# A change to a kernel

A Trainium2 kernel in raw Bass. Each change is traced through the code before it is run; then its result is given, and at the end why.

## The inputs

From the reference program:

~~~python
D_MODEL = 1024
BATCH = 1
SEQ = 512
DEPTH = 2
A_HEADS = 4
A_DK = 64
A_DV = 64
B_HEADS = 8
B_GROUPS = 2
B_HPG = B_HEADS // B_GROUPS
B_DH = 64
C_HEADS = 4
C_DH = 64
MIX_WIDTH = A_HEADS * A_DV + B_HEADS * B_DH + C_HEADS * C_DH
D_FF = 4 * D_MODEL
ROPE_THETA = 500000.0
ROT_DIM = B_DH // 4
EPS = 1e-6
NEG_BIG = -1e30
POS_BIG = 1e30
TINY = 1e-30
HGRN_CHUNK = 64
CMP_BLOCK = 32
CMP_STRIDE = 16
CMP_HIDDEN = 128
SEL_BLOCK = 64
SEL_TOPK = 16
WINDOW = 512
NSA_QBLOCK = 64
FOX_QBLOCK = 128
IN_SPLIT = (
    A_HEADS * A_DK, A_HEADS * A_DK, A_HEADS * A_DV, A_HEADS * A_DV,
    B_HEADS * B_DH,
    B_GROUPS * B_DH, B_GROUPS * B_DH,
    B_GROUPS * B_DH, B_GROUPS * B_DH,
    B_GROUPS * B_DH, B_GROUPS * B_DH,
    3 * B_HEADS,
    C_HEADS * C_DH, C_HEADS * C_DH, C_HEADS * C_DH, C_HEADS,
)
IN_WIDTH = sum(IN_SPLIT)
GRID_W = 64
Q_BLOCK = 128
A_HEAD_DIM = 64
A_ROT = A_HEAD_DIM // 4
A_Q = A_HEADS * 2 * A_HEAD_DIM
A_K = A_HEADS * 2 * A_HEAD_DIM
B_NOPE = 64
def setup_inputs(seed=0):
    out = dict(first_inputs(seed))
    for name, value in second_inputs(seed + 1).items():
        if name != "x":
            out[name + "_2"] = value
    return out
def setup_inputs(seed=0):
    import zlib
    import numpy as np
    out = dict(_drawn_inputs(seed))
    spreads = {}
    factors = {'hgrn_lb_logits': 2.873,
     'hgrn_onorm_g': 4.092,
     'nsa_qn_g': 8.0,
     'nsa_kn_g': 8.0,
     'nsa_cmp_pos': 5.445,
     'fox_qn_g': 5.579,
     'fox_kn_g': 6.067,
     'fox_fb': 27.41,
     'even_lam_q1_2': 7.242,
     'even_lam_k1_2': 8.0,
     'even_lam_q2_2': 8.0,
     'even_lam_k2_2': 6.391,
     'even_subln_g_2': 33.202,
     'even_q_norm_g_2': 8.0,
     'even_w_uq_2': 2.927,
     'even_kv_norm_g_2': 8.0,
     'odd_rel_bias_2': 43.86,
     'b_router_group_2': 6.918,
     'b_router_expert_2': 20.98}
    for name, (base, spread) in spreads.items():
        noise = np.random.default_rng([zlib.crc32(name.encode()), seed]).standard_normal(out[name].shape)
        drawn = base * np.exp(spread * noise) if base else spread * noise
        out[name] = jnp.asarray(drawn.astype(out[name].dtype))
    for name, factor in factors.items():
        out[name] = (out[name] * factor).astype(out[name].dtype)
    return out
~~~

## The kernel

This version passes the check below. Parts that the changes do not touch are left out, as marked.

~~~python
import math
from contextlib import ExitStack
# ... lines 3 to 8 stand in the diff
AX = mybir.AxisListType
ADD, SUB, MUL, MAX, MIN = ALU.add, ALU.subtract, ALU.mult, ALU.max, ALU.min
NEG = -1e30
TINY = 1e-30
# ... lines 13 to 24 left out
NCONST = _o
def constants():
    import numpy as np
    c = np.zeros((128, NCONST), np.float32)
    def at(name):
# ... lines 30 to 56 left out
    tok = 2 * (128 * np.arange(4)[None, :, None] + p[:, None, None]) + np.arange(2)[None, None, :]
# ... lines 58 to 65 left out
    def __init__(self, handle):
        self.h, self.n = handle, 0
    def add(self, k):
        self.n += k
        return (self, self.n)
class Queue:
    def __init__(self, prog, name, chained):
        self.prog, self.name, self.chained = prog, name, chained
        self.sem = prog.sem("q_" + name)
        self.eng = {"pe": prog.nc.tensor, "dve": prog.nc.vector, "act": prog.nc.scalar,
                    "pool": prog.nc.gpsimd, "sp": prog.nc.sync}[name]
        self.seen = {}
    def wait(self, *deps):
        for sem, value in flat(deps):
            if self.seen.get(sem, 0) < value:
                self.seen[sem] = value
                self.eng.wait_ge(sem.h, value)
    def __call__(self, fn, *deps, chain=None):
        chain = self.chained if chain is None else chain
        self.wait(deps, self.last() if chain else ())
        tok = self.sem.add(1)
        fn(self.eng).then_inc(self.sem.h, 1)
        return tok
    def last(self):
        return (self.sem, self.sem.n)
    def dma(self, sem, fn, *deps):
        self.wait(deps)
        tok = sem.add(16)
        fn(self.eng).then_inc(sem.h, 16)
# ... lines 95 to 103 left out
class Ring:
    def __init__(self, bufs, free=()):
        self.bufs = bufs
        self.free = [free for _ in bufs]
        self.held = [False] * len(bufs)
        self.at = 0
    def take(self):
        for _ in self.bufs:
            i = self.at
            self.at = (self.at + 1) % len(self.bufs)
            if not self.held[i]:
                self.held[i] = True
                return i, self.bufs[i], self.free[i]
        raise RuntimeError("all held")
    def give(self, i, *toks):
        self.held[i] = False
        self.free[i] = toks
# ... lines 121 to 143 left out
class Program:
    def __init__(self, nc, ctx, A, out):
        self.nc, self.ctx, self.A, self.out = nc, ctx, A, out
        self.nsem = 0
        self.T = Queue(self, "pe", False)
        self.V = Queue(self, "dve", True)
        self.C = Queue(self, "act", True)
# ... lines 151 to 157 stand in the diff
                     ("idx", "w", "row", "gath", "turn", "xt", "up", "sig", "v", "down", "y", "out")}
        self.top = 0
    def sem(self, name):
        self.nsem += 1
        return Sem(self.ctx.enter_context(self.nc.semaphore(f"{name}_{self.nsem}")))
# ... lines 163 to 168 stand in the diff
        assert self.top <= self.total, self.top
        return o
    def now(self):
        return (self.T.last(), self.V.last(), self.C.last(), self.G.last())
    def mm(self, out, pairs, *deps, start=True, stop=True, skip=False):
        def fn(e):
            n = len(pairs)
            for i, (a, b) in enumerate(pairs):
                r = e.matmul(out, a, b, start=(start and i == 0), stop=(stop and i == n - 1),
                             skip_group_check=skip)
            return r
        return self.T(fn, *deps)
    def tr(self, items, *deps):
        ident = self.ident
        def fn(e):
            for o, i in items:
                k = i.shape[0]
                r = e.transpose(o, i, ident[0:k, 0:k])
            return r
        return self.T(fn, *deps)
    def tt(self, out, a, b, op, *deps, q=None, **kw):
        return (q or self.V)(lambda e: e.tensor_tensor(out, a, b, op), *deps, **kw)
    def ts(self, out, a, s1, s2, op0, op1=None, *deps, q=None, **kw):
        if op1 is None:
            return (q or self.V)(lambda e: e.tensor_scalar(out, a, s1, None, op0), *deps, **kw)
        return (q or self.V)(lambda e: e.tensor_scalar(out, a, s1, s2, op0, op1), *deps, **kw)
    def stt(self, out, a, s, b, op0, op1, *deps, **kw):
        return self.V(lambda e: e.scalar_tensor_tensor(out, a, s, b, op0, op1), *deps, **kw)
    def act(self, out, a, f, *deps, chain=None, **kw):
        return self.C(lambda e: e.activation(out, a, f, **kw), *deps, chain=chain)
    def red(self, out, a, op, *deps, negate=False, chain=None):
        return self.V(lambda e: e.tensor_reduce(out, a, AX.X, op, negate=negate), *deps, chain=chain)
    def rec(self, out, a, *deps):
        return self.V(lambda e: e.reciprocal(out, a), *deps)
# ... lines 203 to 206 left out
    def copy(self, out, a, *deps, **kw):
        return self.V(lambda e: e.tensor_copy(out, a), *deps, **kw)
# ... lines 209 to 220 left out
    def wissue(self, slot, deps):
        if self.wnext >= len(self.chunks):
            return
        i = self.wnext
        self.wnext += 1
        if slot not in self.wsem:
            self.wsem[slot] = self.sem("w")
        for fn in self.chunks[i](self.m(slot, 4096)):
            tok = self.Y.dma(self.wsem[slot], fn, *deps)
        self.wready[i] = (slot, tok)
    def wtake(self):
        slot, tok = self.wready[self.wuse]
        self.wuse += 1
        return slot, self.m(slot, 4096), tok
    def wgive(self, slot, *deps, keep=True):
        if keep:
            self.wissue(slot, deps)
def dram_chunk(src, k, cols, parts=128):
    c0, n = cols
    def make(buf):
        dst = buf[0:parts, 0:k * n].rearrange("p (k n) -> p k n", k=k)
        s = src[:, c0:c0 + n].rearrange("(k p) n -> p k n", p=parts)
        return [lambda e: e.dma_start(dst, s)]
    return make
def bc(ap, axis, n):
    a = ap.unsqueeze(axis)
    sh = list(a.shape)
    sh[axis] = n
    return a.broadcast_to(sh)
def weight_chunks(A):
    out = []
    for l in range(2):
        w = A["w_in"][l]
        out.append(dram_chunk(w, 8, (0, 512)))
        for c in range(512, 3100, 512):
            out.append(dram_chunk(w, 8, (c, min(512, 3100 - c))))
        for which in range(2):
# ... lines 258 to 268 stand in the diff
    def mla(buf):
        a = buf[:, 0:1536].rearrange("p (k n) -> p k n", k=2)
        return [lambda e: e.dma_start(a, A["even_w_uq_2"][0].rearrange("(k p) n -> p k n", p=128)),
                lambda e: e.dma_start(buf[:, 1536:2560], A["even_w_ukv_2"][0])]
    out.append(mla)
    for n in range(2):
        out.append(dram_chunk(A["even_w_o_2"][0], 8, (512 * n, 512)))
# ... lines 276 to 287 left out
def build(nc, A, out):
    ctx = ExitStack()
    with ctx:
        P = Program(nc, ctx, A, out)
# ... lines 292 to 296 left out
        finish(P)
def setup(P):
    A = P.A
# ... lines 300 to 306 stand in the diff
        return P.m(co + o, w)
    P.ident = const("ident")
    P.cmask, P.utri, P.ustr, P.ones = const("mask"), const("utri"), const("ustr"), const("ones")
    P.hm = const("hm").rearrange("p (l n) -> p l n", l=8)
    P.rope = const("rope").rearrange("p (t n) -> p t n", t=4)
    P.ropec = const("ropec")
    P.cmadd = const("cmadd").rearrange("p (t n) -> p t n", t=4)
    P.cmmul = const("cmmul").rearrange("p (t n) -> p t n", t=4)
    P.tokid = const("tokid")
    sm = P.alloc(1120)
    P.g = []
    n = 0
    def take(w):
        nonlocal n
        n += w
        return P.m(sm + n - w, w)
    pairs = [(P.m(co, NCONST), A["c_main"])]
    P.lg = take(4).rearrange("p (j l) -> p j l", j=2)
# ... lines 325 to 336 left out
    P.small = take(160)
    P.lbw = take(24)
    P.eps = take(4)
    assert n <= 1120
    xs = P.sem("x")
    for t in range(4):
        P.xload = P.Y.dma(xs, (lambda t: lambda e: e.dma_start(P.X[:, t, :], A["x"][0, 128 * t:128 * t + 128, :]))(t))
    P.cload = P.load(pairs)
    P.wstart(weight_chunks(A), P.slots)
    P.V(lambda e: e.memset(P.eps[:, 0:1], 0.0))
    P.L0 = P.top
    P.jA = P.m(P.L0, 0 + 512)
    P.V.wait(P.cload, P.xload)
    P.C.wait(P.cload, P.xload, P.V.last())
    P.T.wait(P.cload, P.xload)
# ... lines 352 to 355 left out
    t = P.tt(w, P.lg, bc(mx, 2, 2), SUB)
    t = P.act(w, w, ACT.Exp, t)
    P.red(mx, w, ADD, t)
    P.rec(mx, mx)
    P.tt(w, w, bc(mx, 2, 2), MUL)
    P.lb = P.lbw[:, 8:12].rearrange("p (l j) -> p l j", l=2)
    P.tt(P.lb[:, 0, :], w[:, :, 0], w[:, :, 0], SUB)
    P.tt(P.lb[:, 1, :], w[:, :, 0], w[:, :, 1], ADD)
# ... lines 364 to 372 stand in the diff
            ss = P.small[:, t:t + 1]
            P.act(xn, P.X[:, t, :], ACT.Square, fr, P.V.last(), accum_out=ss)
            r = P.rsqrt(ss, 1.0 / D, 1e-6, P.C.last())
# ... lines 376 to 407 stand in the diff
        self.P, self.n = P, 0
    def __call__(self, out, a, *deps):
        self.n += 1
        if self.n % 2:
            return self.P.act(out, a, ACT.Copy, *deps, chain=False)
        return self.P.copy(out, a, *deps, chain=False)
def head_norm(P, x, n, d, gain, scratch, *deps):
    sq = scratch[:, 0:n * d].rearrange("p (n d) -> p n d", n=n)
# ... lines 416 to 435 left out
def mark(P, name):
    pass
class Rings:
    def __init__(self, P, o, deps):
        def ring(n):
            nonlocal o
            r = Ring([P.m(o + 512 * i, 512) for i in range(n)], deps)
            o += 512 * n
            return r
        self.S, self.E, self.T, self.M = ring(3), ring(4), ring(3), ring(2)
        self.sc = 0
    SIZE = 12 * 512
def softmax_rows(P, R, qk, nk, mask, sums, negm, ready):
    b, bank, bf = P.banks.take()
    s = bank[:, 0:nk]
    tk = P.mm(s, qk, bf, ready)
    ei, eb, ef = R.E.take()
    if mask is not None:
        m, mdeps = mask
        si, sb, sf = R.S.take()
        v = P.V(lambda e: e.tensor_tensor_reduce(sb[:, 0:nk], s, m, -1.0, 3e38, ADD, MIN, negm), tk, sf, mdeps,
                chain=False)
# ... lines 458 to 465 left out
def turn_and_apply(P, R, ev, ei, eb, x, nk, vf, out, odeps, start, dv):
    n = nk // 128
    b, bank, bf = P.banks.take()
    tk = P.tr([(bank[:, 128 * i:128 * i + 128], eb[:, 128 * i:128 * i + 128]) for i in range(n)], x, bf)
    R.E.give(ei, tk)
    ti, tb, tf = R.T.take()
# ... lines 472 to 474 left out
    tk = P.mm(out, [(tb[:, 128 * i:128 * i + 128], vf(i)) for i in range(n)], c, odeps, start=start, skip=True)
    R.T.give(ti, tk)
    yield tk
def first_layer(P, l):
    A, g = P.A, P.g[l]
    ev = Evac(P)
    base = P.L0
    PJo = base
    PJ = P.m(PJo, 4 * 2588).rearrange("p (t n) -> p t n", t=4)
    MIXo = PJo + 4 * 2588
# ... lines 485 to 584 stand in the diff
    flat_ = lambda a: a.rearrange("p j n -> p (j n)")
    P.copy(flat_(Pf), flat_(Ff))
    P.V(lambda e: e.memset(flat_(Sf), 1.0))
    acc = [P.banks.take() for _ in range(2)]
    first = [True, True]
    scratch_o = W + 8 * 1024
    AR = Ring([P.m(scratch_o + 512 * i, 512) for i in range(3)], P.now())
    used = ()
    def pv(h, items, c, last):
        b, bank, bf = acc[h // 2]
        def fn(e):
            for i, (a, s, t) in enumerate(items):
                o = bank[:, (h % 2) * 256 + 64 * t:(h % 2) * 256 + 64 * t + 64]
                r = e.matmul(o, a, PJ[:, s, 64 * h:64 * h + 64], start=(first[h // 2] and i == 0),
                             stop=(last and i == len(items) - 1), skip_group_check=True)
            return r
# ... lines 601 to 609 left out
    def unit(q, k, h, lev, qk_ready):
        rows = slice(64 * (h % 2), 64 * (h % 2) + 64)
        j = h // 2
        b, bank, bf = P.banks.take()
        ai, ab, af = AR.take()
        if lev < 8:
            def fn(e):
                for t in range(4):
                    s = slice(128 * t, 128 * t + 128)
                    r = e.matmul(bank[:, s], k[rows, j, s], q[rows, j, s], start=True, stop=True)
                return r
# ... lines 621 to 626 left out
            def fn(e):
                for i, (s, t) in enumerate(((0, 1), (2, 3))):
                    r = e.matmul(bank[:, 128 * i:128 * i + 128], k[rows, j, 128 * s:128 * s + 128],
                                 q[rows, j, 128 * t:128 * t + 128], start=True, stop=True)
                return r
# ... lines 632 to 636 left out
            def fn(e):
                for s in range(2):
                    r = e.matmul(bank[:, 256 * s:256 * s + 256], k[rows, j, 128 * s:128 * s + 128],
                                 q[rows, j, 256:512], start=True, stop=True)
                return r
# ... lines 642 to 647 left out
        tk = pv(h, items, c, lev == 9)
# ... lines 649 to 651 left out
        ready = P.now()
# ... lines 653 to 672 left out
    ph = P.now()
# ... lines 674 to 678 left out
    G = P.m(W + 2048, 1024).rearrange("p (t n) -> p t n", t=4)
# ... lines 680 to 688 left out
    ev = Evac(P)
    ph = P.now()
    R = Rings(P, W, ph)
# ... lines 692 to 705 left out
        b, bank, bf = P.banks.take()
# ... lines 707 to 711 left out
        tk = P.tr([(v[:, i, :], qc[:, 128 * i:128 * i + 128]) for i in range(4)]
                  + [(bank2[:, 128 * i:128 * i + 128], PJ[:, t, c_:c_ + 128]) for i, c_ in enumerate((1280, 1536))],
                  c, bf, bf2)
# ... lines 715 to 741 left out
        b, bank, bf = P.banks.take()
        tk = P.tr([(bank[0:64, 0:32], pr)], pl, bf)
# ... lines 744 to 751 left out
        slot, buf, wt = P.wtake()
        w1 = buf[0:64, :].rearrange("p (l n) -> p l n", l=32)
        b, bank, bf = P.banks.take()
        ho = bank[:, 0:62].rearrange("p (g n) -> p g n", g=2)
        tk = P.mm(ho, [(w1[:, i, :], TG[:, :, i:i + 16 * 30 + 1:16]) for i in range(32)], wt, tg, bf)
        b2, bank2, bf2 = P.banks.take()
        tk2 = P.mm(bank2[:, 0:1], [(w1[:, i, :], pos[:, which, i:i + 1]) for i in range(32)], e, bf2)
# ... lines 759 to 773 left out
            def fn(e, bank=bank):
                for gg in range(2):
                    r = e.matmul(bank[0:31, 64 * gg:64 * gg + 64], hv[:, gg, 0:31], w2[:, 0, :], start=True, stop=True)
                return r
# ... lines 778 to 797 left out
            def fn(e, bank=bank):
                for gg in range(2):
                    r = e.matmul(bank[:, 64 * gg:64 * gg + 64], hr[:, gg].rearrange("p i n -> p (i n)"), w2[:, 1, :],
                                 start=True, stop=True)
                return r
# ... lines 803 to 810 left out
    SUM = P.m(H0 + 1600, 192)
# ... lines 812 to 828 left out
            def fn(e):
                for h in range(4):
                    rows = slice(64 * gg, 64 * gg + 64)
                    r = e.matmul(v[:, h, 0:31], QT[rows, h, 128 * t:128 * t + 128], KC[rows, 0:31],
                                 start=True, stop=True)
                return r
# ... lines 835 to 846 left out
        b, bank, bf = P.banks.take()
        tk = P.tr([(bank[:, 128 * i:128 * i + 128], eb[:, 128 * i:128 * i + 128]) for i in range(2)], x, bf)
        R.E.give(ei, tk)
        ti, tb, tf = R.T.take()
# ... lines 851 to 853 left out
        b, bank, bf = P.banks.take()
        def fn(e):
            for gg in range(2):
                r = e.matmul(bank[:, 256 * gg:256 * gg + 256], tb[:, 128 * gg:128 * gg + 128], VB[gg],
                             start=True, stop=True)
            return r
        tk = P.T(fn, c, bf)
        R.T.give(ti, tk)
        dst = MIX[:, t, 256:768].rearrange("p (h d) -> p h d", h=8)
# ... lines 863 to 878 left out
        for tk in turn_and_apply(P, R, ev, ei, eb, x, nk, lambda j: PJ[:, j, vc:vc + 64],
                                 ob[1][:, 64 * h:64 * h + 64], ob[2], h == 0, 64):
# ... lines 881 to 899 left out
    ev = Evac(P)
    ph = P.now()
    R = Rings(P, W, ph)
# ... lines 903 to 911 left out
        b, bank, bf = P.banks.take()
        tk = P.tr([(bank[:, 128 * i:128 * i + 128], PJ[:, t, 1816 + 128 * i:1816 + 128 * i + 128]) for i in range(4)],
                  r, bf)
# ... lines 915 to 930 left out
    b, bank, bf = P.banks.take()
    cq = P.m(H0 + 32, 16)
    def fn(e):
        for t in range(4):
            for j in range(t + 1):
                r = e.matmul(bank[:, 4 * t:4 * t + 4], P.utri if j == t else P.ones, lv[:, j, :],
                             start=(j == 0), stop=(j == t))
        return r
    tk = P.T(fn, x, bf)
    cr = P.copy(cq, bank[:, 0:16], tk)
    P.banks.give(b, cr)
    lb = P.m(H0 + 64, 512)
    for h in range(4):
        r = P.copy(lb.rearrange("p (t n) -> p t n", t=4), bc(lv[:, :, h], 2, 128), P.T.last())
        b, bank, bf = P.banks.take()
        def fn(e, bank=bank):
            for t in range(4):
                for j in range(t + 1):
                    r = e.matmul(bank[:, 128 * t:128 * t + 128], lb[:, 128 * j:128 * j + 128],
                                 P.utri if j == t else P.ones, start=(j == 0), stop=(j == t))
            return r
        tk = P.T(fn, r, bf)
        e = P.act(NC[:, h, :], bank[:, :], ACT.Copy, tk, ph, scale=-1.0)
        P.banks.give(b, e)
    ready = P.now()
    mark(P, 'fox prep')
    SUM = P.m(H0 + 576, 64)
# ... lines 958 to 978 left out
        for tk in turn_and_apply(P, R, ev, ei, eb, x, nk, lambda j: PJ[:, j, vc:vc + 64],
                                 ob[1][:, 64 * h:64 * h + 64], ob[2], h == 0, 64):
# ... lines 981 to 1006 left out
    ph = P.now()
# ... lines 1008 to 1012 left out
def second_layer(P, l):
    o = P.L0
    alpha = 4 ** 0.25
# ... lines 1016 to 1025 stand in the diff
def even_mixer(P):
    A = P.A
# ... lines 1028 to 1046 stand in the diff
    KT = P.m(w0 + 2048, 2048).rearrange("p (i n) -> p i n", i=4)
    HB = P.HTo
    sc = P.m(HB, 512)
    lam4 = P.m(HB + 512, 256).rearrange("p (w n) -> p w n", w=4)
# ... lines 1051 to 1070 left out
    for t in range(4):
        r = rope(P, QKV[:, t, 0:1024].rearrange("p (n d) -> p n d", n=16), 16, 8, P.rope[:, t, :], sc)
        for q, dst, scale in ((0, QT, 0.125), (1, KT, 1.0)):
# ... lines 1074 to 1076 left out
            e = P.act(dst[:, :, 128 * t:128 * t + 128], bank[:, :].rearrange("p (i n) -> p i n", i=4), ACT.Copy,
                      tk, ph, scale=scale)
            P.banks.give(b, e)
    ready = P.now()
    SUM = P.m(HB + 1416, 64)
# ... lines 1082 to 1104 left out
        for tk in turn_and_apply(P, R, ev, e0, b0, x, 512, lambda j: QKV[:, j, 1024 + 128 * h:1024 + 128 * h + 128],
                                 ob[1][:, 128 * h:128 * h + 128], ob[2], h == 0, 128):
# ... lines 1107 to 1114 left out
        dst = MIX[:, t, 0:512]
# ... lines 1116 to 1120 left out
    ph = P.now()
    slot, buf, wt = P.wtake()
    wuq = buf[:, 0:1536].rearrange("p (k n) -> p k n", k=2)
    wukv = buf[:, 1536:2560]
    UQ = P.m(o, 3072).rearrange("p (t n) -> p t n", t=4)
# ... lines 1126 to 1134 left out
        b, bank, bf = P.banks.take()
        tk = P.tr([(bank[:, 128 * i:128 * i + 128], LC[:, t, 128 * i:128 * i + 128]) for i in range(3)], r, bf)
        LT = P.m(ro, 384)
        c = P.copy(LT, bank[:, 0:384], tk, P.T.last())
        P.banks.give(b, c)
        for c0, n in ((0, 512), (512, 256)):
# ... lines 1141 to 1144 left out
        for c0 in (0, 512):
# ... lines 1146 to 1150 left out
    scale = (96.0) ** -0.5
    mark(P, 'mla proj')
    for hg in range(2):
        mark(P, 'hg')
        R = Rings(P, ro, P.now())
        for t in range(4):
# ... lines 1157 to 1161 left out
            for q in range(2):
# ... lines 1163 to 1166 left out
                e = P.act((QT2, KT2)[q][:, :, 128 * t:128 * t + 128],
                          bank[0:96, :].rearrange("p (i n) -> p i n", i=4), ACT.Copy, tk, ph,
                          scale=(scale, 1.0)[q])
                P.banks.give(b, e)
        ready = P.now()
        mark(P, 'mla prep')
        ob2 = {}
        def att2(t, i):
# ... lines 1175 to 1181 left out
            c0 = 128 * (4 * hg + i) + 64
# ... lines 1183 to 1187 left out
        def fin2(t):
# ... lines 1189 to 1194 left out
            c0 = 512 + 256 * hg
# ... lines 1196 to 1203 left out
        run_lagged(units2())
    return MIX
def odd_mixer(P):
    A = P.A
# ... lines 1208 to 1227 stand in the diff
    def load_bias(h):
        i, tb, f = TB.take()
        P.Y.dma(rsem[i], lambda e: e.dma_start(tb[0:64, :], rel[h, :, 1:15, :].rearrange("c j n -> c (j n)")), f, ready)
        tk = P.Y.dma(rsem[i], lambda e: e.dma_start(tb[64:128, :], rel[h, :, 0:14, :].rearrange("c j n -> c (j n)")), f)
        tbt[h] = (i, tb, tk)
    def prep(hp):
        qi, qb, qf = QK.take()
# ... lines 1235 to 1257 left out
    def att(hp, hh, t, st):
# ... lines 1259 to 1263 left out
        ti, tb, ttok = tbt[h]
# ... lines 1265 to 1274 left out
        for tk in turn_and_apply(P, R, ev, ei, eb, x, 512, lambda j: QKV[:, j, 2048 + 64 * h:2048 + 64 * h + 64],
                                 ob[1][:, 64 * t:64 * t + 64], ob[2], t == 0, 64):
# ... lines 1277 to 1279 left out
    def fin(hp, hh, st):
# ... lines 1281 to 1287 left out
        e = P.tt(QKV[:, :, 64 * h:64 * h + 64], ob[1][:, 0:256].rearrange("p (t d) -> p t d", t=4),
                 bc(r, 2, 64), MUL)
        P.banks.give(ob[0], e)
    run_lagged(units())
    return QKV
def experts(P, l):
# ... lines 1294 to 1300 stand in the diff
    ini = P.load([(P.tab[l][:, :], A["c_big"])])
    wr = P.m(o, 288).rearrange("p (k n) -> p k n", k=8)
    rb = P.m(o + 288, 36)
    ei = P.m(o + 324, 32)
    wl = P.load([(wr[:, :, 0:4], A["w_router_group_2"][l].rearrange("(k p) n -> p k n", p=128)),
                 (wr[:, :, 4:36], A["w_router_expert_2"][l].rearrange("(k p) n -> p k n", p=128)),
                 (rb[:, 0:4], A["b_router_group_2"][l].partition_broadcast(128)),
                 (rb[:, 4:36], A["b_router_expert_2"][l].partition_broadcast(128)),
                 (ei, A["c_eio"])], ph)
    b, bank, bf = P.banks.take()
    def fn(e):
        for t in range(4):
            for k in range(8):
                r = e.matmul(bank[:, 36 * t:36 * t + 36], P.HT[:, k, 128 * t:128 * t + 128], wr[:, k, :],
                             start=(k == 0), stop=(k == 7))
        return r
    tk = P.T(fn, hd, wl, bf)
# ... lines 1318 to 1356 left out
    b, bank, bf = P.banks.take()
    def fn(e):
        for t in range(4):
            for j in range(t + 1):
                r = e.matmul(bank[:, 32 * t:32 * t + 32], P.ustr if j == t else P.ones, ohs[:, j, :],
                             start=(j == 0), stop=(j == t))
        for j in range(4):
            r = e.matmul(bank[:, 128:160], P.ones, ohs[:, j, :], start=(j == 0), stop=(j == 3))
        return r
    tk = P.T(fn, r, bf)
# ... lines 1367 to 1383 left out
    P.cnt_ready = P.copy(P.memu[:, 152:153], mc)
# ... lines 1385 to 1392 left out
    il = P.load([(IDX[0:CAP, 0, :], P.tab[l][0:CAP, :])], sct, P.now())
    hx = P.V(lambda e: e.tensor_single_scalar(IDX[0:CAP, 1, :], IDX[0:CAP, 0, :], 1, ALU.logical_shift_right), il)
    mark(P, 'router')
    o1 = o + 1300
    XG = Ring([P.m(o1 + 1024 * i, 1024) for i in range(2)])
    XT = Ring([P.m(o1 + 2048 + 8 * CAP * i, 8 * CAP) for i in range(2)])
# ... lines 1399 to 1405 stand in the diff
        P.wissue(e0, (ph,))
        e0 += 4096
    gsem = [P.sem("gx") for _ in range(2)]
    ysem = [P.sem("ys") for _ in range(2)]
    z = [P.V((lambda b_: lambda e: e.memset(b_, 0.0))(b_), ph) for b_ in XG.bufs]
    ev = Evac(P)
# ... lines 1412 to 1415 left out
        tk = P.G.dma(gsem[gi], lambda e: e.indirect_dma_start(
            gb[0:CAP, :], None, P.xd[:, :], bass.IndirectOffsetOnAxis(IDX[0:CAP, 1, e_:e_ + 1], 0),
            bounds_check=S - 1, oob_is_err=False), gf, hx, xd, z)
# ... lines 1419 to 1424 left out
        for half in range(2):
# ... lines 1426 to 1438 left out
    def up(e_, cur):
        xi, xv, cs = cur
        outs = []
        for _ in range(2):
            slot, buf, wt = P.wtake()
            w = buf.rearrange("p (k n) -> p k n", k=8)
            b, bank, bf = P.banks.take()
            def fn(e, bank=bank, w=w):
                for c in range(4):
                    for k in range(8):
                        r = e.matmul(bank[:, CAP * c:CAP * c + CAP], w[:, k, 128 * c:128 * c + 128], xv[:, k, :],
                                     start=(k == 0), stop=(k == 7))
                return r
# ... lines 1452 to 1463 left out
        hi, hb, hf = HD.take()
# ... lines 1465 to 1468 left out
    def down(e_, hi, hb, x):
        slot, buf, wt = P.wtake()
# ... lines 1471 to 1487 left out
    def give(slot, tk):
        P.wgive(slot, tk, keep=slot not in xtra or P.wnext < P.wuse_end)
    P.wuse_end = P.wuse + 3 * NE
# ... lines 1491 to 1497 left out
        down(e_, *hdn)
    mark(P, 'experts')
    for q in (P.T, P.V, P.C, P.G, P.Y):
# ... lines 1501 to 1506 stand in the diff
                ytok, ph)
    alpha = 4 ** 0.25
    for t in range(4):
        x = P.X[:, t, :]
        P.ts(x, x, alpha, None, MUL, None, yl, ph)
        for k in range(2):
            P.stt(x, YB[:, t, k, :], gt[:, t, k:k + 1], x, MUL, ADD)
def overflow(P, l, IDX, xtra, XGb, XTb, HDb, SGb, YYb):
    nc, A = P.nc, P.A
# ... lines 1516 to 1528 left out
def overflow_block(P, l, e_, r_, slots, XGb, XTb, HDb, SGb, YYb):
    nc, A = P.nc, P.A
    T, V, C, G, Y = nc.tensor, nc.vector, nc.scalar, nc.gpsimd, nc.sync
# ... lines 1532 to 1537 left out
    for buf, name, k in ((wg, "w_gate_2", 8), (wu, "w_up_2", 8), (wd, "w_down_2", 4)):
# ... lines 1539 to 1546 left out
    T.wait_ge(s["gath"], 16)
    T.wait_ge(s["w"], 48)
    xv = XTb.rearrange("p (k n) -> p k n", k=8)
    bk = [b for b in P.banks.bufs[0:6]]
    for half in range(2):
# ... lines 1552 to 1555 left out
    for half in range(2):
        V.wait_ge(s["turn"], half + 1)
        V.tensor_copy(xv[:, 4 * half:4 * half + 4, :],
                      bk[half][:, :].rearrange("p (k n) -> p k n", k=4)).then_inc(s["xt"], 1)
    T.wait_ge(s["xt"], 2)
    for buf, bank in ((wg, bk[2]), (wu, bk[3])):
# ... lines 1562 to 1566 left out
        t.then_inc(s["up"], 1)
    C.wait_ge(s["up"], 1)
    C.activation(SGb, bk[2][:, :], ACT.Exp, scale=-1.0).then_inc(s["sig"], 1)
    V.wait_ge(s["sig"], 1)
    V.tensor_scalar(SGb, SGb, 1.0, None, ADD).then_inc(s["v"], 1)
# ... lines 1572 to 1576 left out
    V.wait_ge(s["up"], 2)
    V.tensor_tensor(HDb, SGb, bk[3][:, :], MUL).then_inc(s["v"], 1)
    T.wait_ge(s["v"], 4)
# ... lines 1580 to 1600 left out
    ph = P.now()
    for t in range(4):
        tk = P.Y.dma(s, (lambda t: lambda e: e.dma_start(P.out[0, 128 * t:128 * t + 128, :], P.X[:, t, :]))(t), ph)
# ... lines 1604 to 1610 left out
def kernel(**inputs):
# ... lines 1612 to 1627 left out
    for n, a in data.items():
        arrays[f"in_{n}"] = a
        A[n] = nc.dram_tensor(f"in_{n}", a.shape, mybir.dt.from_np(a.dtype), kind="ExternalInput").ap()
# ... lines 1631 to 1638 left out
~~~

## The check

Each version is built for the chip and then run in the instruction-level simulator with its race detector on. The run must end, and the outputs must be finite and agree with the reference within bounds. A version can fail by a data race, a semaphore race, a deadlock, NaN or inf, wrong values, a read of memory that it has not written, or a refusal by the build. The simulator fills memory that was never written with NaN and refuses most reads of bytes that still belong to an earlier tile.

## Change 1, to the kernel above

~~~diff
--- before.py
+++ after.py
@@ -3,6 +3,7 @@
 import concourse.bass as bass
 from concourse import mybir
 F32 = mybir.dt.float32
+F32R = mybir.dt.float32r
 U32 = mybir.dt.uint32
 ALU = mybir.AluOpType
 ACT = mybir.ActivationFunctionType
@@ -151,7 +152,10 @@
         self.G = Queue(self, "pool", True)
         self.Y = Queue(self, "sp", False)
         self.total = 52900
-        self.mem = ctx.enter_context(nc.sbuf_tensor("mem", [128, self.total], F32))
+        at = (nc.sbuf_base + 31) // 32 * 32
+        ctx.enter_context(nc.sbuf_tensor("arena", [128, self.total], F32))
+        self.mem = nc.alloc_sbuf_tensor_at("mem", [128, self.total], F32, offset=at)
+        self.at, self.rounded = at, {}
         self.memu = ctx.enter_context(nc.sbuf_tensor("memu", [128, 160], U32))
         self.banks = Ring([ctx.enter_context(nc.psum_tensor(f"ps{i}", [128, 512], F32)) for i in range(8)])
         self.osem = {n: ctx.enter_context(nc.semaphore("over_" + n)) for n in
@@ -163,6 +167,12 @@
     def m(self, off, n, parts=128, p0=0):
         assert off + n <= self.total, (off, n)
         return self.mem[p0:p0 + parts, off:off + n]
+    def r(self, off, n):
+        assert off + n <= self.total and n <= 4096, (off, n)
+        if (off, n) not in self.rounded:
+            self.rounded[off, n] = self.nc.alloc_sbuf_tensor_at(f"r{off}_{n}", [128, n], F32R,
+                                                                offset=self.at + 4 * off)
+        return self.rounded[off, n][:, :]
     def alloc(self, n):
         o = self.top
         self.top += n
@@ -258,11 +268,12 @@
             out.append(dram_chunk(A["nsa_cmp_w1"][l, which], 32, (0, 128), parts=64))
         for n in range(2):
             out.append(dram_chunk(A["w_o"][l], 8, (512 * n, 512)))
-        for c in range(8):
-            out.append(dram_chunk(A["w_up"][l], 8, (512 * c, 512)))
-        for n in range(2):
-            for kq in range(4):
-                out.append(dram_chunk(A["w_down"][l, 1024 * kq:1024 * kq + 1024, :], 8, (512 * n, 512)))
+        for half in range(2):
+            for c in range(4 * half, 4 * half + 4):
+                out.append(dram_chunk(A["w_up"][l], 8, (512 * c, 512)))
+            for n in range(2):
+                for kq in range(2 * half, 2 * half + 2):
+                    out.append(dram_chunk(A["w_down"][l, 1024 * kq:1024 * kq + 1024, :], 8, (512 * n, 512)))
     w = A["even_w_in_2"][0]
     for c in range(0, 1952, 512):
         out.append(dram_chunk(w, 8, (c, min(512, 1952 - c))))
@@ -300,7 +311,9 @@
     P.X = P.m(P.alloc(4096), 4096).rearrange("p (t n) -> p t n", t=4)
     P.HTo = P.alloc(4096)
     P.HT = P.m(P.HTo, 4096).rearrange("p (k n) -> p k n", k=8)
-    P.slots = [P.alloc(4096) for _ in range(4)]
+    P.slots = [P.alloc(4096) for _ in range(3)]
+    P.spare = P.alloc(4096)
+    P.pieces = Ring([P.spare + 1024 * i for i in range(4)])
     co = P.alloc(NCONST)
     def const(name):
         o, w = OFF[name]
@@ -364,9 +377,19 @@
     P.tt(P.lb[:, 1, :], P.lb[:, 1, :], w[:, :, 0], SUB)
     P.olb = P.lbw[:, 12:16].rearrange("p (l j) -> p l j", l=2)
     P.ts(P.olb, P.lb, -1.0, 1.0, MUL, ADD)
-def transpose_x(P, scratch, norm=None, deps=()):
+class Split:
+    def __init__(self, P, hi, lo, n):
+        self.P, self.n = P, n
+        self.hi, self.lo = P.r(hi, n), P.r(lo, n)
+        self.hif = P.m(hi, n)
+    def view(self, pattern, **kw):
+        return self.hi.rearrange(pattern, **kw), self.lo.rearrange(pattern, **kw), self.hif.rearrange(pattern, **kw)
+def transpose_x(P, src_of, scratch, norm=None, deps=(), lo=None, ready=()):
     done = []
     ring = Ring([P.m(scratch + 1024 * i, 1024) for i in range(2)], deps)
+    tmp = Ring([P.m(scratch + 2048 + 512 * i, 512) for i in range(2)], deps)
+    if lo is not None:
+        hr, lr, hf = Split(P, P.HTo, lo, 4096).view("p (k n) -> p k n", k=8)
     for t in range(4):
         if norm is not None:
             i, xn, fr = ring.take()
@@ -376,32 +399,89 @@
             src = xn
             rd = P.act(xn, P.X[:, t, :], ACT.Copy, r, scale=ss)
         else:
-            src, rd = P.X[:, t, :], P.V.last()
+            src, rd = src_of(t), ready
         for half in range(2):
             b, bank, bf = P.banks.take()
             v = bank[:, :].rearrange("p (k n) -> p k n", k=4)
             tk = P.tr([(v[:, k, :], src[:, 128 * (4 * half + k):128 * (4 * half + k) + 128]) for k in range(4)],
                       rd, bf)
-            dst = P.HT[:, 4 * half:4 * half + 4, 128 * t:128 * t + 128]
+            at = (slice(None), slice(4 * half, 4 * half + 4), slice(128 * t, 128 * t + 128))
+            if lo is None:
+                e = P.copy(P.HT[at], v, tk, deps, chain=False)
+                P.banks.give(b, e)
+                done.append(e)
+                continue
+            x = v
             if norm is not None:
-                e = P.tt(dst, v, bc(norm[:, 4 * half:4 * half + 4], 2, 128), MUL, tk, deps)
+                j, tb, tf = tmp.take()
+                x = tb.rearrange("p (k n) -> p k n", k=4)
+                e = P.tt(x, v, bc(norm[:, 4 * half:4 * half + 4], 2, 128), MUL, tk, tf, deps, chain=False)
+                P.banks.give(b, e)
+                tk2 = e
             else:
-                e = P.copy(dst, v, tk, deps)
-            P.banks.give(b, e)
+                tk2 = tk
+            h = P.act(hr[at], x, ACT.Copy, tk2, deps, chain=False)
+            e = P.tt(lr[at], x, hf[at], SUB, tk2, h, deps, chain=False)
+            if norm is not None:
+                tmp.give(j, e)
+            else:
+                P.banks.give(b, e)
+            done += [e, h]
         if norm is not None:
             ring.give(i, tk)
-        done.append(e)
     return done
-def proj_tok(P, LT, lready, k, n, evac, wap, wtok, slot, keep=True, M=4):
-    for t in range(M):
-        b, bank, bf = P.banks.take()
-        o = bank[:, 0:n]
-        tk = P.mm(o, [(LT[:, kk, 128 * t:128 * t + 128], wap[:, kk, 0:n]) for kk in range(k)],
-                  wtok, bf, lready)
-        e = evac(t, o, tk)
-        P.banks.give(b, e)
-    if slot is not None:
-        P.wgive(slot, tk, keep=keep)
+class Job:
+    def __init__(self, mode, n, hi, lo, evac, acc=None, first=True, last=True, k=8):
+        self.mode, self.n, self.hi, self.lo, self.evac = mode, n, hi, lo, evac
+        self.acc, self.first, self.last, self.k = acc, first, last, k
+def run_dense(P, jobs, ready):
+    plan = [(job, kk) for job in jobs for kk in range(job.k)]
+    made = []
+    held = {}
+    def make(i):
+        job, kk = plan[i]
+        if kk == 0:
+            held["w"] = P.wtake()
+        slot, buf, wt = held["w"]
+        n = job.n
+        w = buf[:, kk * n:kk * n + n]
+        pi, po, pf = P.pieces.take()
+        hi, lo, hf = P.r(po, n), P.r(po + 512, n), P.m(po, n)
+        h = P.act(hi, w, ACT.Copy, wt, pf, chain=False)
+        e = P.tt(lo, w, hf, SUB, wt, pf, h, chain=False)
+        if kk == job.k - 1:
+            P.wgive(slot, h, e)
+        made.append((pi, hi, lo, h, e))
+    depth = len(P.pieces.bufs)
+    for i in range(min(depth - 1, len(plan))):
+        make(i)
+    for i, (job, kk) in enumerate(plan):
+        if i + depth - 1 < len(plan):
+            make(i + depth - 1)
+        if kk == 0 and job.first:
+            job.acc[:] = [P.banks.take() for _ in range(4)]
+        pi, wh, wl, h, e = made[i]
+        xh, xl = job.hi(kk), job.lo(kk)
+        n = job.n
+        def fn(eng):
+            for j in range(4):
+                c = slice(128 * j, 128 * j + 128)
+                if job.mode == "tok":
+                    o = job.acc[j][1][:, 0:n]
+                    pairs = ((xh[:, c], wh), (xh[:, c], wl), (xl[:, c], wh))
+                else:
+                    o = job.acc[j][1][:, :]
+                    pairs = ((wh[:, c], xh), (wh[:, c], xl), (wl[:, c], xh))
+                for m, (a, b) in enumerate(pairs):
+                    r = eng.matmul(o, a, b, start=(job.first and kk == 0 and m == 0),
+                                   stop=(job.last and kk == job.k - 1 and m == 2))
+            return r
+        tk = P.T(fn, h, e, ready, [a[2] for a in job.acc] if kk == 0 and job.first else ())
+        P.pieces.give(pi, tk)
+        if kk == job.k - 1 and job.last:
+            for j in range(4):
+                ev = job.evac(j, job.acc[j][1][:, 0:n], tk)
+                P.banks.give(job.acc[j][0], ev)
     return tk
 class Evac:
     def __init__(self, P):
@@ -485,100 +565,85 @@
     MIX = P.m(MIXo, 4096).rearrange("p (t n) -> p t n", t=4)
     W = MIXo + 4096
     ph = P.now()
-    hdone = transpose_x(P, W, norm=g["g1"], deps=ph)
-    Wend = P.total
+    hdone = transpose_x(P, None, W, norm=g["g1"], deps=ph, lo=MIXo)
+    xn_done = P.now()
     hg = [P.m(W + 1024 * i, 1024).rearrange("p (j n) -> p j n", j=2) for i in range(8)]
     Qf, Ff, Kf, Pf, Sf, Qt, Kt, T1 = hg
-    slot, buf, wt = P.wtake()
-    w = buf.rearrange("p (k n) -> p k n", k=8)
-    xn_done = P.now()
-    for j in range(4):
-        b, bank, bf = P.banks.take()
-        tk = P.mm(bank[:, :], [(w[:, k, 128 * j:128 * j + 128], P.HT[:, k, :]) for k in range(8)], wt, bf, hdone)
+    hi = P.r(P.HTo, 4096).rearrange("p (k n) -> p k n", k=8)
+    lo = P.r(MIXo, 4096).rearrange("p (k n) -> p k n", k=8)
+    hik, lok = (lambda kk: hi[:, kk, :]), (lambda kk: lo[:, kk, :])
+    def gates(j, ps, tk):
         if j < 2:
-            P.banks.give(b, P.act(Qf[:, j, :], bank[:, :], ACT.Copy, tk, xn_done, scale=0.125))
-        else:
-            jj = j - 2
-            a = P.act(T1[:, jj, :], bank[:, :], ACT.Exp, tk, xn_done, scale=-1.0)
-            c = P.act(Kf[:, jj, :], bank[:, :], ACT.Exp)
-            P.banks.give(b, c)
-            P.ts(T1[:, jj, :], T1[:, jj, :], 1.0, None, ADD, None, a, xn_done)
-            P.rec(T1[:, jj, :], T1[:, jj, :])
-            P.ts(Ff[:, jj, :], T1[:, jj, :], P.olb[:, l, jj:jj + 1], P.lb[:, l, jj:jj + 1], MUL, ADD)
-            P.ts(Ff[:, jj, :], Ff[:, jj, :], TINY, None, MAX)
-            P.ts(Kf[:, jj, :], Kf[:, jj, :], 1.0, None, ADD, None, c)
-            P.rec(Kf[:, jj, :], Kf[:, jj, :])
-            P.ts(Kf[:, jj, :], Kf[:, jj, :], P.olb[:, l, jj:jj + 1], None, MUL)
-    P.wgive(slot, tk)
+            return P.act(Qf[:, j, :], ps, ACT.Copy, tk, xn_done, scale=0.125)
+        jj = j - 2
+        a = P.act(T1[:, jj, :], ps, ACT.Exp, tk, xn_done, scale=-1.0)
+        c = P.act(Kf[:, jj, :], ps, ACT.Exp)
+        P.ts(T1[:, jj, :], T1[:, jj, :], 1.0, None, ADD, None, a, xn_done)
+        P.rec(T1[:, jj, :], T1[:, jj, :])
+        P.ts(Ff[:, jj, :], T1[:, jj, :], P.olb[:, l, jj:jj + 1], P.lb[:, l, jj:jj + 1], MUL, ADD)
+        P.ts(Ff[:, jj, :], Ff[:, jj, :], TINY, None, MAX)
+        P.ts(Kf[:, jj, :], Kf[:, jj, :], 1.0, None, ADD, None, c)
+        P.rec(Kf[:, jj, :], Kf[:, jj, :])
+        P.ts(Kf[:, jj, :], Kf[:, jj, :], P.olb[:, l, jj:jj + 1], None, MUL)
+        return c
     pjt = []
-    c0 = 0
-    while c0 < 2588:
-        n = min(512, 2588 - c0)
-        slot, buf, wt = P.wtake()
-        w = buf[:, 0:8 * n].rearrange("p (k n) -> p k n", k=8)
-        def evac(t, o, tk, c0=c0, n=n):
+    def to_pj(c0, n):
+        def evac(t, o, tk):
             r = ev(PJ[:, t, c0:c0 + n], o, tk, ph)
             pjt.append(r)
             return r
-        proj_tok(P, P.HT, hdone, 8, n, evac, w, wt, slot)
-        c0 += n
+        return evac
+    jobs = [Job("feat", 512, hik, lok, gates, acc=[])]
+    for c0 in range(0, 2588, 512):
+        n = min(512, 2588 - c0)
+        jobs.append(Job("tok", n, hik, lok, to_pj(c0, n), acc=[]))
+    run_dense(P, jobs, hdone)
     mark(P, 'proj')
     hgrn(P, l, PJ, MIX, hg, pjt, W)
     nsa(P, l, PJ, MIX, W)
     fox(P, l, PJ, MIX, W)
-    mix_out(P, MIX, lambda t, n, o, tk: P.tt(P.X[:, t, 512 * n:512 * n + 512], P.X[:, t, 512 * n:512 * n + 512],
-                                            o, ADD, tk, chain=False))
+    add = lambda t, n, o, tk: P.tt(P.X[:, t, 512 * n:512 * n + 512], P.X[:, t, 512 * n:512 * n + 512], o, ADD, tk,
+                                   chain=False)
+    mix_out(P, MIX, add, base)
     ph = P.now()
-    hdone = transpose_x(P, W, norm=g["g2"], deps=ph)
-    AT = P.m(base, 16384).rearrange("p (k n) -> p k n", k=32)
-    R2 = Ring([P.m(W + 2048 + 512 * i, 512) for i in range(3)], ph)
-    at = []
-    for c in range(8):
-        slot, buf, wt = P.wtake()
-        w = buf.rearrange("p (k n) -> p k n", k=8)
-        for j in range(4):
-            b, bank, bf = P.banks.take()
-            tk = P.mm(bank[:, :], [(w[:, k, 128 * j:128 * j + 128], P.HT[:, k, :]) for k in range(8)], wt, bf, hdone)
-            ri, rb, rf = R2.take()
-            a = P.act(rb, bank[:, :], ACT.Relu, tk, rf, ph, chain=False)
-            P.banks.give(b, a)
-            s = P.tt(AT[:, 4 * c + j, :], rb, rb, MUL, a, ph, chain=False)
-            R2.give(ri, s)
-            at.append(s)
-        P.wgive(slot, tk)
-    mark(P, 'up')
-    for n in range(2):
-        acc = [P.banks.take() for _ in range(4)]
-        for kq in range(4):
-            slot, buf, wt = P.wtake()
-            w = buf.rearrange("p (k n) -> p k n", k=8)
-            for t in range(4):
-                tk = P.mm(acc[t][1][:, :], [(AT[:, 8 * kq + k, 128 * t:128 * t + 128], w[:, k, :]) for k in range(8)],
-                          wt, acc[t][2], at, start=(kq == 0), stop=(kq == 3))
-                if kq == 3:
-                    xs = P.X[:, t, 512 * n:512 * n + 512]
-                    P.banks.give(acc[t][0], P.tt(xs, xs, acc[t][1][:, :], ADD, tk, chain=False))
-            P.wgive(slot, tk)
-def mix_out(P, MIX, evac, keep=True):
+    hlo = base + 16384
+    hdone = transpose_x(P, None, hlo + 4096, norm=g["g2"], deps=ph, lo=hlo)
+    ah = [P.r(base + 512 * i, 512) for i in range(16)]
+    ahf = P.m(base, 8192).rearrange("p (k n) -> p k n", k=16)
+    al = [P.r(base + 8192 + 512 * i, 512) for i in range(16)]
+    lo2 = P.r(hlo, 4096).rearrange("p (k n) -> p k n", k=8)
+    R2 = Ring([P.m(hlo + 4096 + 512 * i, 512) for i in range(4)], P.now())
+    read = ()
+    for half in range(2):
+        at = []
+        def relu2(c):
+            def evac(j, ps, tk):
+                ri, rb, rf = R2.take()
+                a = P.act(rb, ps, ACT.Relu, tk, rf, chain=False)
+                s = P.tt(rb, rb, rb, MUL, a, chain=False)
+                h = P.act(ah[4 * c + j], rb, ACT.Copy, s, read, ph, chain=False)
+                e = P.tt(al[4 * c + j], rb, ahf[:, 4 * c + j, :], SUB, h, s, read, ph, chain=False)
+                R2.give(ri, e)
+                at.extend((h, e))
+                return a
+            return evac
+        run_dense(P, [Job("feat", 512, lambda kk: hi[:, kk, :], lambda kk: lo2[:, kk, :], relu2(c), acc=[])
+                      for c in range(4)], hdone)
+        jobs = []
+        for n in range(2):
+            acc = []
+            for kq in range(2):
+                jobs.append(Job("tok", 512, (lambda kk, kq=kq: ah[8 * kq + kk]),
+                                (lambda kk, kq=kq: al[8 * kq + kk]),
+                                (lambda t, o, tk, n=n: add(t, n, o, tk)), acc=acc, first=kq == 0, last=kq == 1))
+        read = run_dense(P, jobs, at)
+def mix_out(P, MIX, evac, lo):
     ph = P.now()
-    done = []
-    for t in range(4):
-        for half in range(2):
-            b, bank, bf = P.banks.take()
-            v = bank[:, :].rearrange("p (k n) -> p k n", k=4)
-            tk = P.tr([(v[:, k, :], MIX[:, t, 128 * (4 * half + k):128 * (4 * half + k) + 128]) for k in range(4)],
-                      ph, bf)
-            dst = P.HT[:, 4 * half:4 * half + 4, 128 * t:128 * t + 128]
-            if half:
-                e = P.copy(dst, v, tk, ph, chain=False)
-            else:
-                e = P.act(dst, v, ACT.Copy, tk, ph, chain=False)
-            P.banks.give(b, e)
-            done.append(e)
-    for n in range(2):
-        slot, buf, wt = P.wtake()
-        w = buf.rearrange("p (k n) -> p k n", k=8)
-        proj_tok(P, P.HT, done, 8, 512, lambda t, o, tk: evac(t, n, o, tk), w, wt, slot, keep=keep)
+    done = transpose_x(P, lambda t: MIX[:, t, :], 0, deps=ph, lo=lo, ready=ph)
+    hi = P.r(P.HTo, 4096).rearrange("p (k n) -> p k n", k=8)
+    l_ = P.r(lo, 4096).rearrange("p (k n) -> p k n", k=8)
+    run_dense(P, [Job("tok", 512, lambda kk: hi[:, kk, :], lambda kk: l_[:, kk, :],
+                      (lambda t, o, tk, n=n: evac(t, n, o, tk)), acc=[]) for n in range(2)], done)
 def hgrn(P, l, PJ, MIX, hg, pjt, W):
     g = P.g[l]
     Qf, Ff, Kf, Pf, Sf, Qt, Kt, T1 = hg
@@ -1016,10 +1081,10 @@
     add = lambda t, n, ps, tk: P.stt(P.X[:, t, 512 * n:512 * n + 512], P.X[:, t, 512 * n:512 * n + 512], alpha,
                                      ps, MUL, ADD, tk, chain=False)
     if l == 0:
-        MIX = even_mixer(P)
+        MIX, lo = even_mixer(P), o
     else:
-        MIX = odd_mixer(P)
-    mix_out(P, MIX, add)
+        MIX, lo = odd_mixer(P), o + 12288
+    mix_out(P, MIX, add, lo)
     ln_all(P, l, ("ln1_g_2", "ln1_b_2"), o)
     experts(P, l)
     ln_all(P, l, ("ln2_g_2", "ln2_b_2"), o)
@@ -1028,19 +1093,21 @@
     ev = Evac(P)
     o = P.L0
     ph = P.now()
-    hd = transpose_x(P, 0, None, ph)
+    hd = transpose_x(P, lambda t: P.X[:, t, :], 0, deps=ph, lo=o + 7808, ready=ph)
     QKV = P.m(o, 6144).rearrange("p (t n) -> p t n", t=4)
     LC = P.m(o + 6144, 1664).rearrange("p (t n) -> p t n", t=4)
     MIX = P.m(o + 7808, 4096).rearrange("p (t n) -> p t n", t=4)
     ro = o + 11904
     R = Rings(P, ro, ph)
     w0 = ro + Rings.SIZE
-    for c in range(4):
-        slot, buf, wt = P.wtake()
-        n = 512 if c < 3 else 416
-        w = buf[:, 0:8 * n].rearrange("p (k n) -> p k n", k=8)
-        dst = (lambda t, c=c: QKV[:, t, 512 * c:512 * c + 512]) if c < 3 else (lambda t: LC[:, t, :])
-        proj_tok(P, P.HT, hd, 8, n, lambda t, ps, tk: ev(dst(t), ps, tk, ph), w, wt, slot)
+    hi = P.r(P.HTo, 4096).rearrange("p (k n) -> p k n", k=8)
+    lo = P.r(o + 7808, 4096).rearrange("p (k n) -> p k n", k=8)
+    def to(c):
+        if c < 3:
+            return lambda t, ps, tk: ev(QKV[:, t, 512 * c:512 * c + 512], ps, tk, ph)
+        return lambda t, ps, tk: ev(LC[:, t, :], ps, tk, ph)
+    run_dense(P, [Job("tok", 512 if c < 3 else 416, lambda kk: hi[:, kk, :], lambda kk: lo[:, kk, :], to(c), acc=[])
+                  for c in range(4)], hd)
     pr = P.now()
     mark(P, 'proj')
     QT = P.m(w0, 2048).rearrange("p (i n) -> p i n", i=4)
@@ -1208,20 +1275,21 @@
     ev = Evac(P)
     o = P.L0
     ph = P.now()
-    hd = transpose_x(P, 0, None, ph)
+    hd = transpose_x(P, lambda t: P.X[:, t, :], 0, deps=ph, lo=o + 12288, ready=ph)
     QKV = P.m(o, 12288).rearrange("p (t n) -> p t n", t=4)
     ro = o + 12288
-    R = Rings(P, ro, ph)
-    w0 = ro + Rings.SIZE
-    TB = Ring([P.m(w0 + 896 * i, 896) for i in range(2)], ph)
-    QK = Ring([P.m(P.HTo + 1024 * i, 1024) for i in range(3)])
-    SUM = P.m(P.HTo + 3072, 128)
-    for c in range(6):
-        slot, buf, wt = P.wtake()
-        w = buf.rearrange("p (k n) -> p k n", k=8)
-        proj_tok(P, P.HT, hd, 8, 512, lambda t, ps, tk: ev(QKV[:, t, 512 * c:512 * c + 512], ps, tk, ph), w, wt, slot)
+    hi = P.r(P.HTo, 4096).rearrange("p (k n) -> p k n", k=8)
+    lo = P.r(o + 12288, 4096).rearrange("p (k n) -> p k n", k=8)
+    run_dense(P, [Job("tok", 512, lambda kk: hi[:, kk, :], lambda kk: lo[:, kk, :],
+                      (lambda t, ps, tk, c=c: ev(QKV[:, t, 512 * c:512 * c + 512], ps, tk, ph)), acc=[])
+                  for c in range(6)], hd)
     ready = P.now()
     mark(P, 'proj')
+    R = Rings(P, ro, ready)
+    w0 = ro + Rings.SIZE
+    TB = Ring([P.m(w0 + 896 * i, 896) for i in range(2)], ready)
+    QK = Ring([P.m(P.HTo + 1024 * i, 1024) for i in range(3)], ready)
+    SUM = P.m(P.HTo + 3072, 128)
     rel = A["rel"]
     rsem = [P.sem("rel") for _ in range(2)]
     qkt, tbt = {}, {}
@@ -1294,7 +1362,7 @@
     A = P.A
     o = P.L0
     ph = P.now()
-    hd = transpose_x(P, 0, None, ph)
+    hd = transpose_x(P, lambda t: P.X[:, t, :], 0, deps=ph, ready=ph)
     xs = P.sem("xd")
     for t in range(4):
         xd = P.Y.dma(xs, (lambda t: lambda e: e.dma_start(P.xd[128 * t:128 * t + 128, :], P.X[:, t, :]))(t), ph)
@@ -1399,7 +1467,8 @@
     HD = Ring([P.m(o1 + 4096 + 512 * i, 512) for i in range(2)])
     SG = Ring([P.m(o1 + 5120 + 512 * i, 512) for i in range(2)])
     YY = Ring([P.m(o1 + 6144 + 1024 * i, 1024) for i in range(2)])
-    xtra = []
+    xtra = [P.spare]
+    P.wissue(P.spare, (ph,))
     e0 = o1 + 8192
     while e0 + 4096 <= P.total:
         xtra.append(e0)
@@ -1501,6 +1570,7 @@
         q.wait(P.now(), ytok[-2:])
     overflow(P, l, IDX, xtra, XG.bufs[0], P.m(o1 + 2048, 1024), HD.bufs[0], SG.bufs[0], YY.bufs[0])
     ph = P.now()
+    P.pieces.free = [ph] * 4
     YB = P.m(o, 8192).rearrange("p (t k n) -> p t k n", t=4, k=2)
     P.idle_extra = None
     yl = P.load([(YB[:, t], P.yd[256 * t:256 * t + 256, :].rearrange("(p k) n -> p k n", k=2)) for t in range(4)],
~~~

### Trace

1. The hunks in order.
- `F32R` names `float32r`.
- `mem` becomes a tensor placed at offset `at` over a new `arena` of 52900 words.
- `P.r(off, n)` makes an F32R tensor over the bytes of `mem[off:off+n]`.
- `weight_chunks`: `w_up` and `w_down` chunks are interleaved per half.
- `setup`: three weight slots; the fourth becomes `P.spare`, cut into four `pieces` of 1024 words.
- `transpose_x` gains a hi/lo split and a `tmp` ring; `run_dense` replaces `proj_tok` and takes four banks for each job with `first` set.
- `first_layer`: projections through `run_dense`, lo in MIX; the MLP runs in two halves with `ah`, `al`, `lo2`, `R2`.
- `mix_out`, `second_layer`, `even_mixer` and `odd_mixer` get a lo region; the odd rings move after the projection.
- `experts`: `P.spare` joins `xtra`; `P.pieces.free = [ph] * 4` after `overflow`.

2. Space and aliasing. `total` is unchanged and `mem` lies over `arena`, so SBUF use does not grow. The slots still take 4 x 4096 words, so `L0` is 24576 + NCONST + 1120 as before; NCONST is left out. In the MLP, `ah` is base..8192, `al` 8192..16384, `lo2` 16384..20480, and `xn`, `tmp` and `R2` end at or below base+23552. This is below W+8192+1536 = base+24176, which `hgrn` uses, so the region fits.

3. Operands. `hr`, `lr`, `hi`, `lo`, `ah` and `al` are F32R SBUF tensors written by ScalarE or VectorE and read by TensorE, with both matmul operands F32R. The outputs are `[128, n]` with n at most 512, one bank each. Each `tt` has at most one PSUM input (`x` or `v`). `hf` reads under the name `mem` the bytes written as `r…`, after `h`. On engines writing float32r the Trainium skill does not say.

4. `run_dense`, pieces and slots. Pieces 0, 1 and 2 are made first. Trip 0 makes piece 3, runs its matmuls and gives piece 0 with `tk`. Trip 1 takes piece 0 with `pf` equal to that `tk`, so the rewrite waits for TensorE's read. At `kk == 7`, `P.wgive(slot, h, e)` carries only the last ACT and DVE tokens. These are semaphore counts, and the Trainium skill, "PSUM — Partial Sum Buffer", states that the ScalarE and VectorE queues are strict FIFO and that attached increments fire on completion. The DMA refill therefore follows all the reads of the slot.

5. Chunk order. Half 0 issues up c=0..3, then down (n0,kq0), (n0,kq1), (n1,kq0), (n1,kq1). The jobs consume them in that order, with `ah[8*kq+kk]` holding hidden rows 2048·half + 1024·kq + 128·kk, which match the chunk rows. `start` is set once per bank and `stop` at kq=1, kk=7. The three products omit only lo·lo. The indices agree.

6. Banks. The n=0 and n=1 jobs each take four banks, and each set is given back after evacuation with the evac token. In `transpose_x` without norm, the bank is read by `h` (ACT) and then by `e` (DVE, which waits on `h`), and it is given with `e`. Both readers are covered.

7. `transpose_x` with norm. `tmp` slot j is written by DVE after `tf`, read by `h`, then read by `e`, which waits on `h`, and given with `e`. `xn` is given with the last transpose. The first call's lo lies in MIX, which `hgrn` writes later. Those lines are left out, but `ready = P.now()` and `ph = P.now()` stand before its output stage.

8. `relu2`. For half 1, `h` and `e` wait on `read`, the last down matmul of half 0, before they overwrite `ah` and `al`. `R2` starts from `P.now()`, taken after the transposes that used the same words. This suspicion closes.

9. The `add` evacuation in the two-half MLP. The line is `P.tt(P.X[...], P.X[...], o, ADD, tk, chain=False)`. Half 0 and half 1 both read and write `X[:, t, 512n:512n+512]` on DVE. In the passing code each such slice was updated once between two `P.now()` points. What orders half 1's add after half 0's add?
- Half 1's add waits only on `tk` from TensorE, which waited on `at`. `at` holds the DVE tokens of half 1's `e`, issued after half 0's adds.
- By the FIFO count of step 4, those tokens imply that the adds have completed.
- In addition, the banks of half 0 are given with the add tokens, and TensorE waits on them when it retakes the banks. Half 1's up jobs take 16 banks from a ring of 8, so every add token is waited on by TensorE before half 1's down matmuls.

The order holds through TensorE.

10. `Ring.take` in `P.pieces` returns offsets; `free` starts as `()`. The spare words are unwritten at first, and `h` writes `po..po+n` before `e` reads `hf`. For the last chunk n = 2588 − 2560 = 28, and `buf[:, kk*28:kk*28+28]` matches `dram_chunk`'s `(k n)` layout.

11. `transpose_x(P, …, 0, …)` builds `ring` and `tmp` as views only, and nothing is written without norm. `mix_out` in `first_layer` uses lo=base, over PJ, guarded by `ph`. In the even layer lo=o lies over QKV, while MIX is at o+7808. In the odd layer the source is QKV at o..12288 and lo is at o+12288, so they are disjoint. There `MIX[:, t, 0:1024]` is read as before. In `even_mixer`, R starts at o+11904 = 7808+4096, just past lo.

12. `experts`. `P.wissue(P.spare, (ph,))` waits on `ph`, which covers TensorE's last piece reads. `give` stops refilling an extra slot once `wnext >= wuse_end`. The spare is issued before `wuse_end` is set, with chunks well inside the 3·NE expert chunks. At the start the three base slots plus the extras hold the next chunks. An extra slot is refilled only with an expert chunk, so no dense chunk lands in the spare. `overflow` receives `xtra` with the spare first, and how it picks slots is left out. `P.pieces.free = [ph] * 4` uses `ph` taken after the all-queue wait and the overflow. After l=1 `wissue` returns on exhausted chunks.

13. The removed `xn_done` placement. `xn_done` is now taken before the jobs and still follows the transposes. `gates` writes `Qf`, `Kf` and `T1` after it. `Ff` at W+1024 is written by chained DVE ops behind a `ts` that waits on `xn_done`, and `tmp` at W+2048 is `Kf`, written by ACT chained behind `a`. The bank is given with `c`, the last PSUM reader.

14. Weighing. No fault is found on the printed lines. The riskiest new access is the second read-modify-write of `X` by `add` with `chain=False`, closed by TensorE's wait on the bank tokens in `P.T(fn, h, e, ready, [a[2] for a in job.acc] …)`. The remaining doubts are the builder's treatment of aliased F32R tensors and the left-out overflow lines. The version is expected to pass.

Verdict before the run: it passes the check (chance of passing: 66 in 100).

### Result

The version read memory that it had not written, or went out of bounds.

~~~text
RuntimeError: Attempt to read data for sbuf tensor mem_49 (id: 7) accessed memory that's potentially conflicting with
  - r4096_4096_106 (line 173, 
~~~

## Trying a fix

The message refuses a read through `mem_49` because the bytes conflict with `r4096_4096_106`; the text is cut after line 173, the `alloc_sbuf_tensor_at` call in `P.r`. Offset 4096 and width 4096 are `P.HTo`. In the first `transpose_x`, `h` writes `hr`, the `r` tensor, and `e` then subtracts `hf`, which `Split` made with `P.m`. `e` waits on `h`, so order is sound, but the bytes now belong to the other tensor. The added line `self.hif = P.m(hi, n)` set it off. The readback must use the tensor that wrote the bytes. Another wait would not change ownership, and a second copy would need space. The same slip stands in `run_dense` (`P.m(po, n)`) and in `relu2` (`ahf`), so all three are mended.

~~~diff
--- before.py
+++ after.py
@@ -382,5 +382,5 @@
         self.P, self.n = P, n
         self.hi, self.lo = P.r(hi, n), P.r(lo, n)
-        self.hif = P.m(hi, n)
+        self.hif = self.hi
     def view(self, pattern, **kw):
         return self.hi.rearrange(pattern, **kw), self.lo.rearrange(pattern, **kw), self.hif.rearrange(pattern, **kw)
@@ -447,7 +447,7 @@
         w = buf[:, kk * n:kk * n + n]
         pi, po, pf = P.pieces.take()
-        hi, lo, hf = P.r(po, n), P.r(po + 512, n), P.m(po, n)
+        hi, lo = P.r(po, n), P.r(po + 512, n)
         h = P.act(hi, w, ACT.Copy, wt, pf, chain=False)
-        e = P.tt(lo, w, hf, SUB, wt, pf, h, chain=False)
+        e = P.tt(lo, w, hi, SUB, wt, pf, h, chain=False)
         if kk == job.k - 1:
             P.wgive(slot, h, e)
@@ -610,5 +610,4 @@
     hdone = transpose_x(P, None, hlo + 4096, norm=g["g2"], deps=ph, lo=hlo)
     ah = [P.r(base + 512 * i, 512) for i in range(16)]
-    ahf = P.m(base, 8192).rearrange("p (k n) -> p k n", k=16)
     al = [P.r(base + 8192 + 512 * i, 512) for i in range(16)]
     lo2 = P.r(hlo, 4096).rearrange("p (k n) -> p k n", k=8)
@@ -623,5 +622,5 @@
                 s = P.tt(rb, rb, rb, MUL, a, chain=False)
                 h = P.act(ah[4 * c + j], rb, ACT.Copy, s, read, ph, chain=False)
-                e = P.tt(al[4 * c + j], rb, ahf[:, 4 * c + j, :], SUB, h, s, read, ph, chain=False)
+                e = P.tt(al[4 * c + j], rb, ah[4 * c + j], SUB, h, s, read, ph, chain=False)
                 R2.give(ri, e)
                 at.extend((h, e))
~~~

Each high part is now written and read back through one tensor at the same addresses, and the waits on `h` stay. No space or semaphore count changes. The new risk is VectorE taking a float32r input beside a float32 one. Later reads through `mem` of words last written through an `r` tensor, on left-out lines, could also be refused, and numeric bounds are still untested. The printed regions are written again before use, so passing is somewhat more likely than not. Chance of passing: 66 in 100.

The patched version was refused by the build.

~~~text
DOES NOT COMPILE: (TensorTensor: I-134)Source Kernel "kernel:"File "kernel.py",line 200 [INTERNAL_ERROR] [NCC_IBIR228] State buffer allocation failed: total size of tensors that need to be allocated in state buffer to execute I-134 exceeds state buffer per-partition capacity.
Total accessed bytes per partition: 244376
Tensor details:
mem_49: 211600 Bytes per Partition and total of: 27084800 Bytes in SB
r4096_4096_106: 16384 Bytes per Partition and total of: 2097152 Bytes in SB
r38440_4096_107: 16384 Bytes per Partition and total of: 2097152 Bytes in SB
SB partition size: 229376
[cut]
~~~

### A second try, on top of the first

The run leaves the first try's cause untested, since the build stopped it; its patch fell short by giving one instruction a third large operand. The printed text, cut at the end, rejects TensorTensor I-134 because it adds whole named tensors: `mem_49` 211600, `r4096_4096_106` 16384 and `r38440_4096_107` 16384. Their sum is 244368; the message says 244376, against 229376. That is the normed `e` in `transpose_x`: `x` is `tmp` from `mem`, the output is `lr`, and the patched `hf` is `hr`. Before, `hf` was in `mem`, giving 227984. Unnormed `x` is PSUM, and pieces and `relu2` add only two 2048-byte tensors. So only `tmp` needs its own small float32 tensor, at the same bytes. Splitting `hr` and `lr` would touch every matmul reader.

~~~diff
--- before.py
+++ after.py
@@ -174,4 +174,10 @@
                                                                 offset=self.at + 4 * off)
         return self.rounded[off, n][:, :]
+    def f(self, off, n):
+        assert off + n <= self.total, (off, n)
+        if ("f", off, n) not in self.rounded:
+            self.rounded["f", off, n] = self.nc.alloc_sbuf_tensor_at(f"f{off}_{n}", [128, n], F32,
+                                                                     offset=self.at + 4 * off)
+        return self.rounded["f", off, n][:, :]
     def alloc(self, n):
         o = self.top
@@ -388,5 +394,5 @@
     done = []
     ring = Ring([P.m(scratch + 1024 * i, 1024) for i in range(2)], deps)
-    tmp = Ring([P.m(scratch + 2048 + 512 * i, 512) for i in range(2)], deps)
+    tmp = Ring([P.f(scratch + 2048 + 512 * i, 512) for i in range(2)], deps) if norm is not None else None
     if lo is not None:
         hr, lr, hf = Split(P, P.HTo, lo, 4096).view("p (k n) -> p k n", k=8)
~~~

The normed `e` now names 16384 + 16384 + 2048 bytes, well below the limit, and every other printed mixed operation stays below it too. `tmp` is written and read under its own name, and `Kf` and `R2` later write those bytes through `mem` before reading them. The readback repair has still to face the simulator, as have the left-out readers, possible races between the overlapping tensors and the numeric bounds. Passing is more likely than not. Chance of passing: 64 in 100.

The patched version passed the check.

The run confirms the readback through the writer's own tensor and the small `tmp`; the patched version was not run on a chip. It only quiets the check: addresses, values and waits are unchanged. The three readback edits were not tested singly. The second forecast errs on "`R2` later write those bytes": in the second call `tmp` starts at `hlo + 6144`, where `R2` ends. `Kf` does cover the first call's `tmp`.

## Why change 1 failed

The simulator's rule is in the check: most reads of bytes that still belong to another tensor are refused. Before the change all these words were written and read under `mem`, so ownership could not differ.

The build has a rule of its own, shown by its message: each named SBUF tensor that one instruction touches counts at its full size, even where the tensors lie over the same bytes. The failing version stayed under the limit because the readback shared `mem` with `tmp`.

On a chip the read targets the same bytes after the wait on `h`, so the code shows no harm; only the checker objects.

The trace in hindsight. Step 3 reached the place and let it go: "`hf` reads under the name `mem` the bytes written as `r…`, after `h`." It took the order after `h` as sufficient and did not ask whether `mem` had written those bytes itself. The check states the ownership rule, and `P.r` with its `alloc_sbuf_tensor_at` call was printed.

Step 10 repeated the error: "`h` writes `po..po+n` before `e` reads `hf`" is again a write under `r` and a read under `mem`. Step 8 closed `relu2` without looking at `ahf`, the third such read. Step 14 filed the aliasing as a doubt about the builder, although it concerned the simulator's ownership rule, and ranked the `X` update above it.

Step 2 counted space as words of `mem`. That count holds for the layout, but the build also sums whole tensors per instruction, which the first try met when it gave `e` a third large operand. The patched version keeps that sum low with a small `tmp` tensor.

To carry over. When a change places a second tensor over the same SBUF bytes with `alloc_sbuf_tensor_at`, check for each read that the last write went through the same tensor, since a semaphore wait does not transfer ownership in the simulator, and add up the full sizes of the tensors that each instruction names, since the build counts them whole.
